# A change to a kernel

A Trainium2 kernel in Tile. Each change is traced through the code before it is run; then its result is given, and at the end why.

## The inputs

From the reference program:

~~~python
D_MODEL = 2048
BATCH = 1
SEQ = 256
DEPTH = 2
GRID_W = 64
CTX_LEN = 256
HEAD_DIM = 128
NA_HEADS = 8
NA_WIDTH = NA_HEADS * HEAD_DIM
NA_KH_MAX = 8
NA_KW = 16
S5_WIDTH = 1024
S5_GROUP = 16
S5_GROUPS = S5_WIDTH // S5_GROUP
S5_STATE = 64
DT_MIN = 1e-3
DT_MAX = 1e-1
GQA_HEADS = 16
GQA_KV_HEADS = 4
GQA_WIDTH = GQA_HEADS * HEAD_DIM
GQA_KV_WIDTH = GQA_KV_HEADS * HEAD_DIM
ROPE_THETA = 10000.0
Q_BLOCK = 128
EVEN_IN = 4 * NA_WIDTH + 2 * S5_WIDTH
EVEN_OUT = NA_WIDTH + S5_WIDTH
ODD_IN = 2 * GQA_WIDTH + 2 * GQA_KV_WIDTH
DN_ALPHA = (2 * DEPTH) ** 0.25
DN_BETA = (8 * DEPTH) ** -0.25
LN_EPS = 1e-6
RMS_EPS = 1e-6
kernel_name = "hybrid_natten_s5_gqa_flow_backbone"
~~~

The reference program's inputs, by name, type and shape:

~~~text
x: float32 [1, 256, 2048]
c: float32 [1, 2048]
ctx: float32 [1, 256, 2048]
c_ctx: float32 [2048]
ada_w: float32 [2, 2048, 6144]
ada_b: float32 [2, 6144]
ln_g: float32 [2, 2048]
ln_b: float32 [2, 2048]
ev_w_in: float32 [1, 2048, 6144]
ev_w_out: float32 [1, 2048, 2048]
na_rpb: float32 [1, 8, 15, 31]
s5_a_re: float32 [1, 2, 64, 64]
s5_a_im: float32 [1, 2, 64, 64]
s5_log_dt: float32 [1, 2, 64]
s5_b_re: float32 [1, 2, 64, 64, 16]
s5_b_im: float32 [1, 2, 64, 64, 16]
s5_c_re: float32 [1, 2, 64, 16, 64]
s5_c_im: float32 [1, 2, 64, 16, 64]
s5_d: float32 [1, 1024]
s5_glu_w: float32 [1, 1024, 1024]
s5_glu_b: float32 [1, 1024]
od_w_in: float32 [1, 2048, 5120]
od_w_out: float32 [1, 2048, 2048]
q_norm_g: float32 [1, 128]
k_norm_g: float32 [1, 128]
~~~

## The kernel

This version passes the check below. Parts that the changes do not touch are left out, as marked.

~~~python
import math
from contextlib import ExitStack
import numpy as np
import concourse.bass as bass
import concourse.tile as tile
from concourse import mybir
from concourse._compat import with_exitstack
from concourse.masks import make_identity
import concourse._compat as _compat
def _warn_once_fixed(msg, *args, **kwargs):
    kwargs.pop("level", None)
    pass
_compat.warn_once_per_call_stack = _warn_once_fixed
_compat.log.warn_once_per_call_stack = _warn_once_fixed
try:
    import concourse.bass as _b
    _b.log.warn_once_per_call_stack = _warn_once_fixed
except Exception:
    pass
F32 = mybir.dt.float32
F32R = mybir.dt.float32r
I32 = mybir.dt.int32
AF = mybir.ActivationFunctionType
OP = mybir.AluOpType
AX = mybir.AxisListType
P = 128
D = 2048
T = 256
NT = 512
KT = D // P
HD = 128
SCALE = HD ** -0.5
ALPHA = 4.0 ** 0.25
EV_IN = 6144
OD_IN = 5120
NAH = 8
G = 64
GH = 32
Q = 8
NC_ = NT // Q
LN_EPS = 1e-6
RMS_EPS = 1e-6
def dram(t, offset, ap):
    return bass.AP(tensor=t.tensor, offset=t.offset + offset, ap=ap)
class Clock:
    def __init__(self):
        self.t = {"pe": 0.0, "dve": 0.0, "act": 0.0, "dma": 0.0}
        self.last = ("pe", 0.0)
        self.ready = 0.0
    def now(self):
        return self.t["pe"]
    def add(self, e, cost):
        if e == "pe":
            self.t[e] += cost
        else:
            le, lt = self.last
            self.t[e] = max(self.t[e], self.t["pe"], lt if le != e else 0.0) + cost
        self.last = (e, self.t[e])
        self.ready = max(self.ready, self.t[e])
    def dma(self, words):
        self.t["dma"] = max(self.t["dma"], self.t["pe"]) + words * 4 / 300e3
        self.ready = max(self.ready, self.last[1] + 2.5, self.t["dma"] + 2.5)
def _free(ap):
    n = 1
    for d in ap.shape[1:]:
        n *= d
    return n
class Timed:
    def __init__(self, eng, kind, clock):
        self.eng, self.kind, self.clock = eng, kind, clock
# ... lines 71 to 98 left out
def backbone(ctx: ExitStack, tc: tile.TileContext, A, out):
    nc = tc.nc
    clock = Clock()
    V, S, PE = Timed(nc.vector, "dve", clock), Timed(nc.scalar, "act", clock), Timed(nc.tensor, "pe", clock)
    GP, SY = Timed(nc.gpsimd, "dma", clock), Timed(nc.sync, "dma", clock)
    const = ctx.enter_context(tc.tile_pool(name="const", bufs=1))
    small = ctx.enter_context(tc.tile_pool(name="small", bufs=3))
    wpool = ctx.enter_context(tc.tile_pool(name="wpool", bufs=3))
    bigp = ctx.enter_context(tc.tile_pool(name="bigp", bufs=1))
    mm = ctx.enter_context(tc.tile_pool(name="mm", bufs=2, space=bass.MemoryType.PSUM))
    bb = ctx.enter_context(tc.tile_pool(name="bb", bufs=6, space=bass.MemoryType.PSUM))
    dr = ctx.enter_context(tc.tile_pool(name="dr", bufs=1, space=bass.MemoryType.DRAM))
    ctx.enter_context(tc.manual_schedule())
    def bank():
        return bb.tile([P, 512], F32, name="b")
    def mbank():
        return mm.tile([P, 512], F32, name="m")
    def act(o, i, f=AF.Copy, **kw):
        return S.activation(o, i, f, **kw)
    ident = const.tile([P, P], F32, name="ident")
    make_identity(nc, ident)
    big_h = bigp.tile([P, KT, NT], F32R, name="big_h")
    big_l = bigp.tile([P, KT, NT], F32R, name="big_l")
    tabs = const.tile([P, 320], F32, name="tabs")
# ... lines 123 to 127 left out
    vrow = const.tile([nrow, P], F32, name="vrow")
# ... lines 129 to 133 left out
    vcol = const.tile([P, nrow], F32, name="vcol")
    V.tensor_copy(vcol, pv[:, :nrow])
    cst = const.tile([P, KT, 32], F32, name="cst")
    V.memset(cst, 0.0)
    cth = small.tile([P, 32], F32, name="cth")
    act(cth, vcol[:, 0:32], AF.Tanh, scale=0.5)
    chf = small.tile([P, 32], F32, name="chf")
# ... lines 141 to 144 left out
    oh4 = const.tile([4, 4, 32], F32, name="oh4")
    for j in range(4):
        V.tensor_copy(oh4[:, j], ident[:4, j:j + 1].to_broadcast([4, 32]))
    mod = [const.tile([P, 2, 2, KT], F32, name=f"mod{l}") for l in range(2)]
    class Stream:
        PIECE = 1024
        def __init__(self):
            self.jobs, self.raw, self.hi, self.tl = [], {}, {}, {}
            self.i = self.nl = self.nh = self.ns = 0
            self.q = SY
        def add(self, w, ld, k0, nk, c0, ncol):
            n = self.PIECE // ncol
            for k in range(k0, k0 + nk, n):
                self.jobs.append((w, ld, k, min(n, k0 + nk - k), c0, ncol))
        def load(self):
            w, ld, k0, nk, c0, ncol = self.jobs[self.nl]
            r = wpool.tile([P, self.PIECE], F32, name="wraw", bufs=4)
            self.q.dma_start(r[:, :nk * ncol].rearrange("p (k n) -> p k n", k=nk),
                         dram(w, k0 * P * ld + c0, [[ld, P], [P * ld, nk], [1, ncol]]))
            self.raw[self.nl] = r
            self.nl += 1
        def high(self):
            _, _, _, nk, _, ncol = self.jobs[self.nh]
            h = wpool.tile([P, self.PIECE], F32R, name="whi", bufs=4)
            act(h[:, :nk * ncol], self.raw[self.nh][:, :nk * ncol])
            self.hi[self.nh] = h
            self.nh += 1
        def low(self):
            _, _, _, nk, _, ncol = self.jobs[self.ns]
            n = nk * ncol
            r, h = self.raw.pop(self.ns), self.hi.pop(self.ns)
            l = wpool.tile([P, self.PIECE], F32R, name="wlo", bufs=3)
            V.tensor_sub(l[:, :n], r[:, :n], h[:, :n])
            self.tl[self.ns] = (h[:, :n].rearrange("p (k n) -> p k n", k=nk),
                                l[:, :n].rearrange("p (k n) -> p k n", k=nk))
            self.ns += 1
# ... lines 181 to 193 left out
        def get(self):
            self.fill()
            self.i += 1
            return self.tl.pop(self.i - 1)
    ws = Stream()
    W_IN, W_OUT, W_GLU = A["ev_w_in"], A["ev_w_out"], A["s5_glu_w"]
    X_IN, X_OUT = A["od_w_in"], A["od_w_out"]
    bg = []
    def background(g):
        bg.append([g, clock.now()])
        return bg[-1]
    def force(b, done=lambda: False):
        while b in bg and not done():
            clock.t["pe"] = max(clock.t["pe"], b[1])
            step(b)
    LEAD = 2.0
    def due(hint):
        if hint == "dve":
            return clock.t["dve"] - LEAD
        return clock.ready + 0.2
    def step(b):
        clock.ready = clock.now()
        clock.last = ("pe", clock.now())
        try:
            b[1] = due(next(b[0]))
        except StopIteration:
            bg.remove(b)
    def pump():
        more = True
        while more:
            more = False
            for b in list(bg):
                if b[1] <= clock.now():
                    step(b)
                    more = True
    def drain():
        while bg:
            b = min(bg, key=lambda b: b[1])
            clock.t["pe"] = max(clock.t["pe"], b[1])
            step(b)
    def seq(*gens):
        for g in gens:
            yield from g
    def mm3(ps, wh, wl, xh, xl, start, stop):
        PE.matmul(ps, wh, xh, start=start, stop=False)
        PE.matmul(ps, wh, xl, start=False, stop=False)
        PE.matmul(ps, wl, xh, start=False, stop=stop)
    def aform(t0, n, nk=KT, xh=None, xl=None):
        xh, xl = (big_h, big_l) if xh is None else (xh, xl)
        ps = mbank()
        for k in range(nk):
            if k % 8 == 0:
                wh, wl = ws.get()
            mm3(ps[:, :n], wh[:, k % 8, :], wl[:, k % 8, :], xh[:, k, t0:t0 + n], xl[:, k, t0:t0 + n],
                k == 0, k == nk - 1)
            if k % 2 == 1:
                pump()
        return ps
# ... lines 252 to 269 left out
    def ada_columns(l, s, ps, row, n, base):
        for q in range(n // P):
            PE.transpose(ps[:, q * P:(q + 1) * P], row[:, q * P:(q + 1) * P], ident)
    def rsqrt(y, v, n, tmp):
        yi = y.bitcast(I32)
        V.tensor_scalar(yi, v.bitcast(I32), 1, None, op0=OP.logical_shift_right)
        V.tensor_scalar(yi, yi, -1.0, float(0x5F3759DF), op0=OP.mult, op1=OP.add)
        for _ in range(4):
            V.tensor_mul(tmp, y, y)
            V.scalar_tensor_tensor(tmp, tmp, -0.5, v, op0=OP.mult, op1=OP.mult)
            V.scalar_tensor_tensor(y, tmp, 1.5, y, op0=OP.add, op1=OP.mult)
    NA_ACC = 6
    NKS = 5
    UB = 4 * 1024
# ... lines 284 to 317 left out
    Ud = dr.tile([1024, 512], F32, name="Ud")
    Yd = [dr.tile([P, 512], F32, name=f"Yd{m}") for m in range(8)]
    Bd = [dr.tile([P, 512], F32, name=f"Bd{m}") for m in range(8)]
    Gd = [dr.tile([P, 512], F32, name=f"Gd{m}") for m in range(8)]
    Kd = [dr.tile([P, 512], F32, name=f"Kd{m}") for m in range(NKS)]
    Vd = [dr.tile([P, 512], F32, name=f"Vd{m}") for m in range(8)]
    Nd = dr.tile([2, P, D], F32, name="Nd")
    Rd = dr.tile([NAH * 7, 64, 64], F32, name="Rd")
    class Slots:
        def __init__(self, n):
            self.n = n
        def take(self):
            while not self.n:
                clock.ready = clock.now() + 0.5
                yield
            self.n -= 1
        def give(self):
            self.n += 1
    def several(fs, width):
        live, fs = [], list(fs)
        while fs or live:
            while fs and len(live) < width:
                live.append([fs.pop(0), clock.t["dve"] - LEAD])
            b = min(live, key=lambda b: b[1])
            if b[1] <= clock.now():
                clock.ready = clock.now()
                clock.last = ("pe", clock.now())
                try:
                    b[1] = due(next(b[0]))
                except StopIteration:
                    live.remove(b)
            if live:
                b = min(live, key=lambda b: b[1])
            clock.ready = max(clock.now(), b[1])
            yield
    CG = math.sqrt(2.0 / math.pi)
    T5 = {}
    def s5_params(sp, pp):
        l8 = sp.tile([P, 2, 2, G], F32, name="l8")
        pe_t = sp.tile([P, 10, 2, G], F32, name="pe_t")
        bbar = sp.tile([P, 2, G + 1, 16], F32, name="bbar")
        cc = sp.tile([P, 2, G, 16], F32, name="cc")
        dcol = sp.tile([32, G], F32, name="dcol")
        zk = sp.tile([32, 8, 16], F32, name="zk")
        T5.update(l8=l8, pe_t=pe_t, bbar=bbar, cc=cc, dcol=dcol, zk=zk)
        ldt = pp.tile([P, G], F32, name="ldt")
        for k in range(2):
            GP.dma_start(ldt[64 * k:64 * k + 64], dram(A["s5_log_dt"], k * G, [[0, 64], [1, G]]))
        an = pp.tile([G, 2, 2, 64], F32, name="an")
        for s, nm in enumerate(("s5_a_re", "s5_a_im")):
            GP.dma_start(an[:, s], dram(A[nm], 0, [[64, G], [G * 64, 2], [1, 64]]))
        dn = pp.tile([G, 16], F32, name="dn")
        GP.dma_start(dn, dram(A["s5_d"], 0, [[16, G], [1, 16]]))
        bre, bim = cc[:, 0], cc[:, 1]
        dst = {"s5_b_re": bre, "s5_b_im": bim, "s5_c_re": cc[:, 0], "s5_c_im": cc[:, 1]}
        nat = {}
        def load_nat(nm):
            t = pp.tile([G, 2048], F32, name="nat")
            if "_b_" in nm:
                GP.dma_start(t.rearrange("g (k n) -> g k n", k=2),
                             dram(A[nm], 0, [[1024, G], [G * 1024, 2], [1, 1024]]))
            else:
                for k in range(2):
                    GP.dma_start(t.rearrange("g (c k p) -> g c k p", c=16, k=2)[:, :, k],
                                 dram(A[nm], k * G * 1024, [[1024, G], [64, 16], [1, 64]]))
            nat[nm] = t
        def params(nm):
            t = nat.pop(nm)
            for c8 in range(2):
                p = mbank()
                for c_ in range(8):
                    c = c8 * 8 + c_
                    src = t[:, c::16] if "_b_" in nm else t[:, c * P:(c + 1) * P]
                    PE.transpose(p[:, c_ * G:(c_ + 1) * G], src, ident[:G, :G])
                act(dst[nm][:, :, c8 * 8:c8 * 8 + 8], p.rearrange("p (c g) -> p g c", c=8))
        load_nat("s5_b_re")
        yield
        pa = mbank()
        for s in range(2):
            PE.transpose(pa[:, s * G:(s + 1) * G], an[:, s].rearrange("g k p -> g (k p)"), ident[:G, :G])
        PE.transpose(pa[:16, 128:192], dn, ident[:G, :G])
        am = pp.tile([P, 2, G], F32, name="am")
        act(am.rearrange("p s g -> p (s g)"), pa[:, :128])
        V.memset(dcol, 0.0)
        V.tensor_copy(dcol[:16], pa[:16, 128:192])
        V.memset(zk, 0.0)
        V.tensor_copy(zk[:16, 0], ident[:16, :16])
        V.memset(bbar[:, :, G], 0.0)
        ar, ai = am[:, 0], am[:, 1]
        yield
        params("s5_b_re")
        load_nat("s5_b_im")
        yield
        names = {}
        def tl(nm):
            if nm not in names:
                names[nm] = pp.tile([P, G], F32, name="d_" + nm)
            return names[nm]
        def ts(o, i, a, b=None, op0=OP.mult, op1=OP.add):
            if b is None:
                V.tensor_scalar(o, i, a, None, op0=op0)
            else:
                V.tensor_scalar(o, i, a, b, op0=op0, op1=op1)
        MAGIC = 12582912.0
        def vexp(o, x, ta, tb, tc2):
            ts(ta, x, -104.0, 88.8, OP.max, OP.min)
            ts(tb, ta, 1.4426950408889634, MAGIC)
            ts(tb, tb, -MAGIC, None, OP.add)
            ts(tb, tb, -127.0, 128.0, OP.max, OP.min)
            V.scalar_tensor_tensor(ta, tb, -0.693359375, ta, op0=OP.mult, op1=OP.add)
            V.scalar_tensor_tensor(ta, tb, 2.12194440e-4, ta, op0=OP.mult, op1=OP.add)
            ts(ta, ta, -0.4, 0.4, OP.max, OP.min)
            ts(tb, tb, MAGIC + 127.0, None, OP.add)
            ti = tb.bitcast(I32)
            V.tensor_scalar(ti, ti, 23, None, op0=OP.logical_shift_left)
            cs = [1.0 / 5040, 1.0 / 720, 1.0 / 120, 1.0 / 24, 1.0 / 6, 0.5, 1.0, 1.0]
            ts(tc2, ta, cs[0], cs[1])
            for c in cs[2:]:
                V.tensor_mul(tc2, tc2, ta)
                ts(tc2, tc2, c, None, OP.add)
            V.tensor_mul(o, tc2, tb)
        def vsincos(sn, cn, x, ta, tb, h):
            ts(ta, x, 1.0 / (2 * math.pi), MAGIC)
            ts(ta, ta, -MAGIC, None, OP.add)
            rest, prev = 2 * math.pi, x
            for i in range(4):
                c = np.array([rest], np.float32)
                if i < 3:
                    c = (c.view(np.uint32) & np.uint32(0xFFFFF000)).view(np.float32)
                c = float(c[0])
                rest -= c
                V.scalar_tensor_tensor(h, ta, -c, prev, op0=OP.mult, op1=OP.add)
                prev = h
            ts(h, h, 0.5, None)
            V.tensor_mul(ta, h, h)
            sc = [(-1) ** i / math.factorial(2 * i + 1) for i in range(7)]
            co = [(-1) ** i / math.factorial(2 * i) for i in range(8)]
            ts(tb, ta, sc[6], sc[5])
            for c in sc[4::-1]:
                V.tensor_mul(tb, tb, ta)
                ts(tb, tb, c, None, OP.add)
            V.tensor_mul(h, tb, h)
            ts(tb, ta, co[7], co[6])
            for c in co[5::-1]:
                V.tensor_mul(tb, tb, ta)
                ts(tb, tb, c, None, OP.add)
            V.scalar_tensor_tensor(sn, h, 2.0, tb, op0=OP.mult, op1=OP.mult)
            V.scalar_tensor_tensor(cn, h, -2.0, h, op0=OP.mult, op1=OP.mult)
            ts(cn, cn, 1.0, None, OP.add)
        vexp(tl("dt"), ldt, tl("t0"), tl("t1"), tl("t2"))
        yield
        V.tensor_mul(tl("x"), ar, tl("dt"))
        vexp(tl("mag"), tl("x"), tl("t0"), tl("t1"), tl("t2"))
        yield
        V.tensor_mul(tl("x"), ai, tl("dt"))
        vsincos(tl("sn"), tl("cn"), tl("x"), tl("t0"), tl("t1"), tl("t2"))
        yield
        params("s5_b_im")
        pw = pp.tile([P, 10, 2, G], F32, name="pw")
        V.memset(pw[:, 0, 0], 1.0)
        V.memset(pw[:, 0, 1], 0.0)
        V.tensor_mul(pw[:, 1, 0], tl("mag"), tl("cn"))
        V.tensor_mul(pw[:, 1, 1], tl("mag"), tl("sn"))
        den, nr, f = tl("t0"), tl("t1"), pp.tile([P, 2, G], F32, name="f")
        V.tensor_mul(den, ar, ar)
        V.tensor_mul(tl("t2"), ai, ai)
        V.tensor_add(den, den, tl("t2"))
        V.reciprocal(den, den)
        ni = pw[:, 1, 1]
        ts(nr, pw[:, 1, 0], -1.0, None, OP.add)
        V.tensor_mul(f[:, 0], nr, ar)
        V.tensor_mul(tl("t2"), ni, ai)
        V.tensor_add(f[:, 0], f[:, 0], tl("t2"))
        V.tensor_mul(f[:, 1], ni, ar)
        V.tensor_mul(tl("t2"), nr, ai)
        V.tensor_sub(f[:, 1], f[:, 1], tl("t2"))
        for s in range(2):
            V.tensor_mul(f[:, s], f[:, s], den)
        yield
        tp4 = pp.tile([P, 4, G], F32, name="tp4")
        def cpow(lo, cnt, by):
            s0 = lo - by
            xr, xi = pw[:, s0:s0 + cnt, 0], pw[:, s0:s0 + cnt, 1]
            yr = pw[:, by, 0][:, None, :].to_broadcast([P, cnt, G])
            yi = pw[:, by, 1][:, None, :].to_broadcast([P, cnt, G])
            t = tp4[:, :cnt]
            V.tensor_mul(pw[:, lo:lo + cnt, 0], xr, yr)
            V.tensor_mul(t, xi, yi)
            V.tensor_sub(pw[:, lo:lo + cnt, 0], pw[:, lo:lo + cnt, 0], t)
            V.tensor_mul(pw[:, lo:lo + cnt, 1], xr, yi)
            V.tensor_mul(t, xi, yr)
            V.tensor_add(pw[:, lo:lo + cnt, 1], pw[:, lo:lo + cnt, 1], t)
        cpow(2, 1, 1)
        cpow(3, 2, 2)
        cpow(5, 4, 4)
        cpow(9, 1, 1)
        yield
        for s in range(2):
            V.tensor_copy(l8[:, 0, s], pw[:, 8, 0])
        ts(l8[:, 1, 0], pw[:, 8, 1], -1.0, None)
        V.tensor_copy(l8[:, 1, 1], pw[:, 8, 1])
        V.tensor_copy(pe_t[:64], pw[:64])
        V.tensor_copy(pe_t[64:], pw[64:, ::-1])
        yield
        fr = f[:, 0, :, None].to_broadcast([P, G, 16])
        fi = f[:, 1, :, None].to_broadcast([P, G, 16])
        tb = pp.tile([P, G, 16], F32, name="tb")
        V.tensor_mul(bbar[:, 0, :G], bre, fr)
        V.tensor_mul(tb, bim, fi)
        V.tensor_sub(bbar[:, 0, :G], bbar[:, 0, :G], tb)
        yield
        V.tensor_mul(bbar[:, 1, :G], bim, fr)
        V.tensor_mul(tb, bre, fi)
        V.tensor_add(bbar[:, 1, :G], bbar[:, 1, :G], tb)
        load_nat("s5_c_re")
        yield
        params("s5_c_re")
        load_nat("s5_c_im")
        yield
        params("s5_c_im")
        yield
    def s5():
        l8, pe_t, bbar, cc, dcol, zk = (T5[n] for n in ("l8", "pe_t", "bbar", "cc", "dcol", "zk"))
        sp = s5p.enter_context(tc.tile_pool(name="sp", bufs=1, side="right", reuse_waits="tile"))
        St = sp.tile([P, NC_ + 1, 2, G], F32, name="St")
        V.memset(St[:, 0], 0.0)
        sub = ExitStack()
        def subpool(nm):
            sub.close()
            return sub.enter_context(tc.tile_pool(name=nm, bufs=1, side="right", reuse_waits="tile"))
        dp = subpool("s5d")
        pd_t = dp.tile([P, 8, 2, G], F32, name="pd_t")
        V.tensor_copy(pd_t[:64], pe_t[:64, 7::-1])
        V.tensor_copy(pd_t[64:], pe_t[64:, 9:1:-1])
        def load_u(pool, bt):
            u = pool.tile([P, 4, NC_], F32, name="ub", bufs=4)
            SY.dma_start(u, dram(Ud, bt * 4 * 16 * 512, [[64, P], [16 * 512, 4], [1, 64]]))
            return u
        def revj(a):
            return a.rearrange("p (b j) -> p b j", b=2)[:, :, ::-1]
        q_dd, q_dT = Slots(3), Slots(2)
        def drive(bt):
            gs = slice(4 * bt, 4 * bt + 4)
            yield from q_dd.take()
            U = load_u(dp, bt)
            d = dp.tile([P, 2, 4, 16, Q], F32, name="dd", bufs=3)
            t = dp.tile([P, 4, 16, Q], F32, name="dt_")
            b_ = [bbar[:, s, gs, :, None].to_broadcast([P, 4, 16, Q]) for s in range(2)]
            p_ = [pd_t[:, :, s, gs].rearrange("p i g -> p g i")[:, :, None, :].to_broadcast([P, 4, 16, Q])
                  for s in range(2)]
            V.tensor_mul(d[:, 0], b_[0], p_[0])
            V.tensor_mul(t, b_[1], p_[1])
            V.tensor_sub(d[:, 0], d[:, 0], t)
            V.tensor_mul(d[:, 1], b_[0], p_[1])
            V.tensor_mul(t, b_[1], p_[0])
            V.tensor_add(d[:, 1], d[:, 1], t)
            yield
            yield from q_dT.take()
            ps = [bank(), bank()]
            for g in range(4):
                for s in range(2):
                    o = ps[g // 2].rearrange("p (g s n) -> p g s n", g=2, s=2)[:, g % 2, s]
                    PE.transpose(o, d[:, s, g].rearrange("p c i -> p (c i)"), ident)
            dT = dp.tile([P, 4, 2, P], F32, name="dT", bufs=2)
            for i in range(2):
                act(dT[:, 2 * i:2 * i + 2].rearrange("p g s n -> p (g s n)"), ps[i])
            q_dd.give()
            yield
            pw_ = bank().rearrange("p (g s j) -> p g s j", g=4, s=2)
            for g in range(4):
                for s in range(2):
                    PE.matmul(pw_[:64, g, s], dT[:, g, s, :64], U[:, g], start=True, stop=True)
                    PE.matmul(pw_[64:, g, s].rearrange("p (b j) -> p b j", b=2), dT[:, g, s, 64:],
                              revj(U[:, g]), start=True, stop=True)
            act(St[:, 1:, :, gs].rearrange("p j s g -> p g s j"), pw_)
            q_dT.give()
            yield
        yield from several((drive(bt) for bt in range(16)), 4)
        cp = subpool("s5c")
        for j in range(NC_):
            t1 = cp.tile([P, 2, G], F32, name="sc1", bufs=2)
            t2 = cp.tile([P, 2, G], F32, name="sc2", bufs=2)
            V.tensor_mul(t1, St[:, j], l8[:, 0])
            V.tensor_mul(t2, St[:, j, ::-1], l8[:, 1])
            V.tensor_add(t1, t1, St[:, j + 1])
            V.tensor_add(St[:, j + 1], t1, t2)
            yield "dve" if j + 1 < NC_ else None
        for b in range(2):
            sv = St[64:, 32 * b:32 * b + 32]
            tmp = cp.tile([P, 16, 2, G], F32, name="rtmp")
            act(tmp[64:], sv[:, :16])
            act(sv[:, :16], sv[:, 31:15:-1])
            act(sv[:, 16:], tmp[64:, ::-1])
            yield
        kpl = subpool("s5k")
        q_e, q_kp, q_tt, q_ys = Slots(2), Slots(2), Slots(3), Slots(2)
        def outp(bt):
            gs = slice(4 * bt, 4 * bt + 4)
            yield from q_e.take()
            U = load_u(kpl, bt)
            e = kpl.tile([P, 2, 4, 10, 16], F32, name="ee", bufs=2)
            t = kpl.tile([P, 4, 10, 16], F32, name="et")
            c_ = [cc[:, s, gs, None, :].to_broadcast([P, 4, 10, 16]) for s in range(2)]
            p_ = [pe_t[:, :, s, gs].rearrange("p m g -> p g m")[:, :, :, None].to_broadcast([P, 4, 10, 16])
                  for s in range(2)]
            V.tensor_mul(e[:, 0], c_[0], p_[0])
            V.tensor_mul(t, c_[1], p_[1])
            V.tensor_sub(e[:, 0], e[:, 0], t)
            V.tensor_mul(e[:, 1], c_[0], p_[1])
            V.tensor_mul(t, c_[1], p_[0])
            V.scalar_tensor_tensor(e[:, 1], e[:, 1], -1.0, t, op0=OP.mult, op1=OP.subtract)
            di = kpl.tile([32, 4, 32], F32, name="di", bufs=2)
            V.tensor_mul(di, ident[:32, None, :32].to_broadcast([32, 4, 32]),
                         dcol[:, gs, None].to_broadcast([32, 4, 32]))
            yield
            yield from q_kp.take()
            k0 = bank()[:, :P]
            k1 = bank()[:, :P]
            bf = bbar.rearrange("p s g c -> p s (g c)")
            for g in range(4):
                PE.matmul(k0[32 * g:32 * g + 32], di[:, g], zk.rearrange("p m c -> p (m c)"),
                          start=True, stop=False, tile_position=(0, 32 * g))
            for s in range(2):
                for g in range(4):
                    c0 = (4 * bt + g) * 16
                    PE.matmul(k0[32 * g:32 * g + 32], bf[:64, s, c0:c0 + 32],
                              e[:64, s, g, 0:8].rearrange("p m c -> p (m c)"),
                              start=False, stop=s == 1, tile_position=(0, 32 * g))
                for g in range(4):
                    c0 = (4 * bt + g) * 16
                    PE.matmul(k1[32 * g:32 * g + 32], bf[64:, s, c0:c0 + 32],
                              e[64:, s, g, 2:10].rearrange("p m c -> p (m c)"),
                              start=s == 0, stop=s == 1, tile_position=(64, 32 * g))
            kp = kpl.tile([P, 240], F32, name="kp", bufs=2)
            act(kp[:, 112:], k0)
            act(kp[:, :112], k1[:, :112])
            V.tensor_add(kp[:, 112:128], kp[:, 112:128], k1[:, 112:])
            py = bank()[:, :256].rearrange("p (g j) -> p g j", g=4)
            for g in range(4):
                for s in range(2):
                    PE.matmul(py[:, g], e[:, s, g, 1:9].rearrange("p m c -> p (m c)"), St[:, :NC_, s, 4 * bt + g],
                              start=(g == 0 and s == 0), stop=False, skip_group_check=True)
            q_e.give()
            yield
            yield from q_tt.take()
            tt = kpl.tile([P, 4, P], F32, name="tt", bufs=3)
            for g in range(4):
                SY.dma_start(tt[:, g], bass.AP(tensor=kp.tensor, offset=kp.offset + 32 * g * 240 + 112,
                                               ap=[[240, 16], [-16, 8], [1, P]]))
            q_kp.give()
            yield
            yield from q_ys.take()
            for g in range(4):
                PE.matmul(py[:, g], tt[:, g], U[:, g], start=False, stop=True, skip_group_check=True)
            ys = kpl.tile([P, 4, NC_], F32, name="ys", bufs=2)
            yt = kpl.tile([P, 4, NC_], F32, name="yt", bufs=2)
            act(ys, py)
            act(yt, py, AF.Square)
            V.tensor_scalar(yt, yt, 0.044715, 1.0, op0=OP.mult, op1=OP.add)
            V.tensor_mul(yt, yt, ys)
            q_tt.give()
            yield
            act(yt, yt, AF.Tanh, scale=CG)
            act(ys, ys, scale=0.5)
            V.scalar_tensor_tensor(ys, yt, 1.0, ys, op0=OP.add, op1=OP.mult)
            yield
            for g in range(4):
                SY.dma_start(dram(Yd[bt // 2], ((bt % 2) * 4 + g) * 16 * 512, [[64, 8], [512, 16], [1, 64]]), ys[:, g])
            q_ys.give()
            yield
        yield from several((outp(bt) for bt in range(16)), 4)
        sub.close()
    s5t = ExitStack()
    tb5 = s5t.enter_context(tc.tile_pool(name="tb5", bufs=1))
    pp5 = ExitStack()
    pp = pp5.enter_context(tc.tile_pool(name="pp5", bufs=1))
    with tc.tile_pool(name="st", bufs=1, side="right", reuse_waits="tile") as st:
        NB, BK, BC = 8, 2, 256
        xs, ap_, when = {}, {}, {}
        b4 = {}
        def load_x(b):
            t = st.tile([P, 4, BC], F32, name="xs", bufs=2)
            for i, a in enumerate((A["ctx"], A["x"])):
                SY.dma_start(t[:, 2 * i:2 * i + 2, :],
                             dram(a, b * BC, [[D, P], [P * D, 2], [1, BC]]))
            xs[b] = t
        def load_ada(n):
            b, kq = divmod(n, 4)
            if b == NB:
                return
            if kq == 0:
                load_x(b)
                b4[b] = st.tile([4, P], F32, name="b4", bufs=2)
                for s in range(2):
                    GP.dma_start(b4[b][2 * s:2 * s + 2], dram(adb, s * D + b * BC, [[P, 2], [1, P]]))
            t = st.tile([P, 4, 2, BC], F32, name="adp", bufs=4)
            clock.ready = 0.0
            for s in range(2):
                SY.dma_start(t[:, :, s, :], dram(adw, kq * 4 * P * 3 * D + s * D + b * BC,
                                                 [[3 * D, P], [P * 3 * D, 4], [1, BC]]))
            ap_[n], when[n] = t, clock.ready
        apsum = {}
        def ada_piece(n):
            b, kq = divmod(n, 4)
            if b == NB:
                return
            clock.t["pe"] = max(clock.t["pe"], when[n])
            if kq == 0:
                apsum[b] = mbank()
            ps, t = apsum[b], ap_.pop(n)
            for k in range(4):
                for j in range(4):
                    PE.matmul(ps[32 * j:32 * j + 32, :P], cst[:, kq * 4 + k, :],
                              t[:, k, j // 2, (j % 2) * P:(j % 2) * P + P],
                              start=(kq == 0 and k == 0), stop=False, tile_position=(0, 32 * j))
            if kq == 3:
                for j in range(4):
                    PE.matmul(ps[32 * j:32 * j + 32, :P], oh4[:, j], b4[b],
                              start=False, stop=True, tile_position=(0, 32 * j))
            load_ada(n + 4)
        def ada_done(b):
            ps = apsum.pop(b)
            row = st.tile([P, P], F32, name="arow")
            act(row, ps[:, :P])
            pt = mbank()
            PE.transpose(pt[:, :P], row, ident)
            ptv = pt[:, :P].rearrange("p (s h v) -> p s v h", s=2, h=2)[:, :, 0:2]
            V.tensor_copy(mod[0][:, 0, :, 2 * b:2 * b + 2], ptv[:, 0])
            V.tensor_scalar(mod[0][:, 1, :, 2 * b:2 * b + 2], ptv[:, 1], 1.0, None, op0=OP.add)
        def make_h(b):
            for kk in range(BK):
                kt = BK * b + kk
                ps = mbank()
                for t in range(4):
                    PE.transpose(ps[:, t * P:(t + 1) * P], xs[b][:, t, kk * P:(kk + 1) * P], ident)
                hf = st.tile([P, NT], F32, name="hf")
                for v, o in ((1, 0), (0, T)):
                    act(hf[:, o:o + T], ps[:, o:o + T], AF.Identity, scale=mod[0][:, 1, v, kt:kt + 1],
                        bias=mod[0][:, 0, v, kt:kt + 1])
                V.tensor_copy(big_h[:, kt, :], hf)
                V.tensor_sub(big_l[:, kt, :], hf, big_h[:, kt, :])
        acc = [bank() for _ in range(NA_ACC)]
        def first(b, i, wh, wl):
            ct = i % 4
            for k in range(BK):
                kt = BK * b + k
                mm3(acc[i], wh[:, k, ct * P:(ct + 1) * P], wl[:, k, ct * P:(ct + 1) * P],
                    big_h[:, kt, :], big_l[:, kt, :], kt == 0, kt == KT - 1)
        for n in range(4):
            load_ada(n)
        ws.q = GP
        for n in range(4):
            ada_piece(n)
        s5b = background(s5_params(tb5, pp))
        ws.fill()
        for b in range(NB):
            ada_done(b)
            make_h(b)
            for i in range(NA_ACC):
                if i % 2 == 0:
                    ada_piece(4 * (b + 1) + i // 2)
                if i % 4 == 0:
                    w = ws.get()
                first(b, i, *w)
                pump()
            ada_piece(4 * (b + 1) + 3)
        ws.q = SY
    force(s5b)
    pp5.close()
    ph1 = ExitStack()
    Ad = [dr.tile([2, D], F32, name=f"Ad{l}") for l in range(2)]
    uvp = ExitStack()
    uev = uvp.enter_context(tc.tile_pool(name="uev", bufs=2, side="right", reuse_waits="tile"))
    def u_out(m, ps):
        up = uev.tile([P, Q, NC_], F32, name="up")
        act(up, ps.rearrange("p (j i) -> p i j", i=Q))
        GP.dma_start(Ud[m * P:(m + 1) * P, :], up.rearrange("p i j -> p (i j)"))
    for m in range(NA_ACC):
        u_out(m, acc[m])
    for m in range(NA_ACC, 8):
        u_out(m, aform(0, NT))
    uvp.close()
    clock.t["pe"] = max(clock.t.values())
    ev = ph1.enter_context(tc.tile_pool(name="ev", bufs=1, side="right", reuse_waits="tile"))
    def twosilu(o, ps):
        th = ev.tile([P, NT], F32, name="th")
        act(th[:, :ps.shape[1]], ps, AF.Tanh, scale=0.5)
        V.scalar_tensor_tensor(o, th[:, :ps.shape[1]], 1.0, ps, op0=OP.add, op1=OP.mult)
    s5p = ExitStack()
    background(s5())
    for m in range(24 + NKS):
        ps = aform(0, NT)
        gt = ev.tile([P, NT], F32, name="gt")
        if m < 16:
            twosilu(gt, ps)
        else:
            act(gt, ps)
        GP.dma_start((Bd + Gd + Vd + Kd)[m], gt)
    drain()
    s5p.close()
    s5t.close()
    ph1.close()
    ap2 = ctx.enter_context(tc.tile_pool(name="ap2", bufs=2, reuse_waits="tile"))
    ada_have = set()
    def ada_quad(l, s):
        bt = ap2.tile([4, 2, 256], F32, name="abias", bufs=1)
        GP.dma_start(bt, dram(adb, l * 3 * D + s * D, [[256, 4], [1024, 2], [1, 256]]))
        ps = bank()
        tiles, when = {}, {}
        def load(n):
            if n < 2 * KT:
                k, i = divmod(n, 2)
                tiles[n] = ap2.tile([P, 1024], F32, name="aw", bufs=3)
                clock.ready = 0.0
                SY.dma_start(tiles[n], dram(adw, (l * D + k * P) * 3 * D + s * D + i * 1024, [[3 * D, P], [1, 1024]]))
                when[n] = clock.ready
        load(0)
        load(1)
        for n in range(2 * KT):
            k, i = divmod(n, 2)
            load(n + 2)
            clock.ready = when[n]
            yield
            t = tiles.pop(n)
            for j in range(4):
                PE.matmul(ps[32 * j:32 * j + 32, i * 256:i * 256 + 256], cst[:, k, :], t[:, j * 256:j * 256 + 256],
                          start=n == 0, stop=False, tile_position=(0, 32 * j), skip_group_check=True)
        for j in range(4):
            PE.matmul(ps[32 * j:32 * j + 32], oh4[:, j], bt.rearrange("j i n -> j (i n)"), start=False, stop=True,
                      tile_position=(0, 32 * j), skip_group_check=True)
        if s == 2:
            row = ap2.tile([P, 512], F32, name="arow2", bufs=1)
            act(row, ps)
            yield
            for j in range(4):
                SY.dma_start(dram(Ad[l], j * 256, [[D, 2], [1024, 2], [1, 256]]),
                             row[32 * j:32 * j + 2].rearrange("p (i n) -> p i n", i=2))
            yield
        else:
            row = ap2.tile([P, 512], F32, name="arow2", bufs=1)
            act(row, ps)
            yield
            pt = bank()
            for q in range(4):
                PE.transpose(pt[:, q * P:(q + 1) * P], row[:, q * P:(q + 1) * P], ident)
            ptv = pt.rearrange("p (i q j v) -> p i q j v", i=2, q=2, j=4)
            for v in range(2):
                for i in range(2):
                    V.tensor_scalar(mod[l][:, s, v, 8 * i:8 * i + 8].rearrange("p (j q) -> p q j", j=4),
                                    ptv[:, i, :, :, v], float(s), None, op0=OP.add)
            yield
        ada_have.add((l, s))
    adab = background(seq(ada_quad(0, 2), ada_quad(1, 0), ada_quad(1, 1)))
    zs = ExitStack()
    gbp = zs.enter_context(tc.tile_pool(name="gbp", bufs=1, side="right", reuse_waits="tile"))
    gb = gbp.tile([P, 8, NT], F32, name="gb")
    def perm(a):
        return a.rearrange("p (i j) -> p j i", i=Q)
    with tc.tile_pool(name="glu", bufs=1, side="right", reuse_waits="tile") as gp:
        zf = gp.tile([P, 8, NT], F32, name="zf")
        zh = gp.tile([P, 8, NT], F32R, name="zh")
        zl = gp.tile([P, 8, NT], F32R, name="zl")
        for m in range(8):
            SY.dma_start(zf[:, m], Yd[m])
            act(zh[:, m].rearrange("p (j i) -> p j i", i=Q), perm(zf[:, m]))
            V.tensor_sub(*(a[:, m].rearrange("p (j i) -> p j i", i=Q) if a is not zf else perm(a[:, m]) for a in (zl, zf, zh)))
        gg = {}
        gbh = const.tile([P, 8], F32, name="gbh")
        V.tensor_scalar(gbh, vcol[:, 64:72], 0.5, None, op0=OP.mult)
        for m in range(8):
            gg[m] = gp.tile([P, NT], F32, name="gg", bufs=2)
            SY.dma_start(gg[m], Bd[m])
            ps = aform(0, NT, 8, zh, zl)
            th = gp.tile([P, NT], F32, name="gth")
# ... lines 892 to 895 left out
    zap = zs.enter_context(tc.tile_pool(name="zap", bufs=1, side="right", reuse_waits="tile"))
    za = zap.tile([P, NAH, NT], F32, name="za")
    att = ph2.enter_context(tc.tile_pool(name="att", bufs=1, side="right", reuse_waits="tile"))
    zpad = att.tile([56, P], F32, name="zpad")
# ... lines 900 to 902 left out
    def load_bias(h):
        t = att.tile([P, 2, T], F32, name="bias", bufs=1)
        for qt in range(2):
            for r in range(2):
                SY.dma_start(t[64 * r:64 * r + 64, qt].rearrange("p (k c) -> p k c", k=4),
                             dram(Rd, (h * 7 + 3 - 2 * qt - r) * 4096, [[64, 64], [4096, 4], [1, 64]]))
        return t
    def hilo(o, ps, n=512, bufs=1):
        h = att.tile([P, 512], F32R, name=o + "h", bufs=bufs)
        l = att.tile([P, 512], F32R, name=o + "l", bufs=bufs)
        act(h[:, :n], ps)
        V.tensor_sub(l[:, :n], ps, h[:, :n])
        return h, l
    def softmax_pt(pt, n, name):
        h = att.tile([P, 512], F32R, name=name + "h", bufs=1)
        l = att.tile([P, 512], F32R, name=name + "l", bufs=1)
        act(h, pt)
        V.tensor_sub(l, pt, h)
        return h.rearrange("p (k q) -> p k q", k=2), l.rearrange("p (k q) -> p k q", k=2)
    def na_head(h, q, k):
        (qh, ql), (kh, kl) = q, k
        bias = load_bias(h)
        gl = att.tile([P, NT], F32, name="gl")
        SY.dma_start(gl, Gd[h])
        vT = att.tile([P, NT], F32, name="vT")
# ... lines 928 to 945 left out
        pr = att.tile([P, 2, NT], F32, name="pr")
        pr2 = att.tile([P, 2, T], F32, name="pr2")
        mx = att.tile([P, 4], F32, name="mx", bufs=2)
        sm = att.tile([P, 4], F32, name="sm", bufs=2)
# ... lines 950 to 992 left out
    def gate_bcast(l, v, dst):
        SY.dma_start(dst, dram(Ad[l], v * D, [[0, P], [1, D]]))
    scored = set()
    prev = None
    for h in range(NAH):
        if h < NKS:
            kf = att.tile([P, NT], F32, name="kf0")
# ... lines 1000 to 1021 left out
    op = ph3.enter_context(tc.tile_pool(name="op", bufs=1, side="right", reuse_waits="tile"))
    gate = op.tile([P, 2, D], F32, name="gate0")
# ... lines 1024 to 1026 left out
    def norm_stats(tt_, st_, mv, n):
        for t in range(2):
            V.bn_aggr(mv[:, t], st_[:, t])
        ve = small.tile([P, 2], F32, name="ve")
        rs = small.tile([P, 2], F32, name="rs")
        tm = small.tile([P, 2], F32, name="tm")
        V.tensor_scalar(ve, mv[:, :, 1], LN_EPS, None, op0=OP.add)
        rsqrt(rs, ve, 2, tm)
        return rs
    def layer0_half(hf):
        src = (A["ctx"], A["x"])[hf]
        v = 1 - hf
        t = op.tile([P, 2, D], F32, name="t0", bufs=2)
        st_ = op.tile([P, 2, 8, 6], F32, name="st0", bufs=2)
        for n in range(8):
            cs = slice(n * 256, n * 256 + 256)
            xp = op.tile([P, 2, 256], F32, name="xp", bufs=2)
# ... lines 1044 to 1050 left out
    def norm_h1(hf, t, st_):
        v = 1 - hf
        mv = op.tile([P, 2, 2], F32, name="mv", bufs=2)
# ... lines 1054 to 1059 left out
        for k2 in range(8):
# ... lines 1061 to 1065 left out
            hx = op.tile([P, 2, T], F32, name="hx", bufs=2)
# ... lines 1067 to 1076 left out
    a1 = const.tile([P, 2, KT], F32, name="a1")
    b1 = const.tile([P, 2, KT], F32, name="b1")
# ... lines 1079 to 1090 left out
    l1 = ph4.enter_context(tc.tile_pool(name="l1", bufs=1, side="right", reuse_waits="tile"))
    kTh = l1.tile([P, 4, NT], F32R, name="kTh")
    kTl = l1.tile([P, 4, NT], F32R, name="kTl")
    vh = l1.tile([P, 4, 512], F32R, name="vh")
    vl = l1.tile([P, 4, 512], F32R, name="vl")
    grows = l1.tile([P, 2, P], F32, name="grows")
    for i, nm in enumerate(("q_norm_g", "k_norm_g")):
        SY.dma_start(grows[:, i], dram(A[nm], 0, [[0, P], [1, P]]))
    rc = l1.tile([P, 2, 2, P], F32, name="rc")
    rs_ = l1.tile([P, 2, 2, P], F32, name="rs_")
# ... lines 1101 to 1107 left out
    w1 = ph5.enter_context(tc.tile_pool(name="w1", bufs=2, side="right", reuse_waits="tile"))
    def rms(ps4):
        sq = w1.tile([P, 2, 2, P], F32, name="sq", bufs=1).rearrange("p a b d -> p (a b) d")
        act(sq, ps4, AF.Square)
        ss = w1.tile([P, 4], F32, name="ss")
        V.tensor_reduce(ss, sq, axis=AX.X, op=OP.add)
        V.tensor_scalar(ss, ss, 1.0 / HD, RMS_EPS, op0=OP.mult, op1=OP.add)
        r = w1.tile([P, 4], F32, name="rr")
        tm = w1.tile([P, 4], F32, name="rt")
        rsqrt(r, ss, 4, tm)
        return r
    def rope(o, x, i):
        tb = w1.tile([P, 2, 2, P], F32, name="sq", bufs=1)
        for t in range(2):
            c = rc[:, i, t, None, :].to_broadcast([P, 2, P])
            V.tensor_mul(o[:, t], x[:, t], c)
            sw = x[:, t].rearrange("p h (a d) -> p h a d", a=2)[:, :, ::-1]
            V.tensor_mul(tb[:, t].rearrange("p h (a d) -> p h a d", a=2), sw,
                         rs_[:, i, t, None, :].rearrange("p h (a d) -> p h a d", a=2).to_broadcast([P, 2, 2, 64]))
        V.tensor_add(o, o, tb)
    def k_done(hf, n, ps):
        p4 = ps.rearrange("p t (h d) -> p (t h) d", h=2)
        r = rms(p4)
        kn = w1.tile([P, 4, P], F32, name="kn")
        V.tensor_mul(kn, p4, r[:, :, None].to_broadcast([P, 4, P]))
        kf = w1.tile([P, 2, 2, P], F32, name="kf")
# ... lines 1134 to 1159 left out
    w1 = ph4.enter_context(tc.tile_pool(name="w2", bufs=2, side="right", reuse_waits="tile"))
    background(ada_quad(1, 2))
    def l1_pair(hp, qp, gl):
# ... lines 1163 to 1167 left out
        qh = w1.tile([P, 512], F32R, name="qh", bufs=1)
        ql = w1.tile([P, 512], F32R, name="ql", bufs=1)
# ... lines 1170 to 1173 left out
        def head(h):
# ... lines 1175 to 1181 left out
            pr = w1.tile([P, 2, NT], F32, name="pr1")
            mx = w1.tile([P, 2], F32, name="mx1")
            sm = w1.tile([P, 2], F32, name="sm1")
# ... lines 1185 to 1195 left out
            for kk in range(2):
# ... lines 1197 to 1201 left out
                ph = w1.tile([P, 2, T], F32R, name=f"ph{kk}")
                pl_ = w1.tile([P, 2, T], F32R, name=f"pl{kk}")
# ... lines 1204 to 1213 left out
            zt = w1.tile([P, T], F32, name="zt", bufs=1)
# ... lines 1215 to 1217 left out
            yield
        yield from several((head(h) for h in range(2)), 2)
    taken = set()
    prev = None
    for hp in range(8):
        ps = bform(T)
        r = rms(ps.rearrange("p t (h d) -> p (t h) d", h=2))
        qs = w1.tile([P, 4], F32, name="qs")
        V.tensor_scalar(qs, r, SCALE, None, op0=OP.mult)
        force(prev, lambda: hp - 1 in taken)
        qf = w1.tile([P, 2, 2, P], F32, name="qf", bufs=1)
        rope(qf, ps.rearrange("p t (h d) -> p t h d", h=2), 0)
        gl = []
        for h in range(2):
            pg = aform(T, T)[:, :T]
            th = w1.tile([P, T], F32, name="th1", bufs=1)
            act(th, pg, AF.Tanh, scale=0.5)
            g_ = w1.tile([P, T], F32, name=f"gl1{h}")
# ... lines 1236 to 1241 left out
    with tc.tile_pool(name="fin", bufs=1, side="right", reuse_waits="tile") as fp:
        gate1 = fp.tile([P, D], F32, name="gate1")
        gate_bcast(1, 0, gate1)
        t = fp.tile([P, 2, D], F32, name="t1")
        st_ = fp.tile([P, 2, 8, 6], F32, name="st1")
        for n in range(8):
            cs = slice(n * 256, n * 256 + 256)
            xp = fp.tile([P, 2, 256], F32, name="xp1", bufs=2)
            GP.dma_start(xp, dram(Nd, n * 256, [[D, P], [P * D, 2], [1, 256]]))
            gbr = fp.tile([P, 2, 256], F32, name="gbr", bufs=2)
# ... lines 1252 to 1260 left out
        gf = fp.tile([P, 2, D], F32, name="gf")
        GP.dma_start(gf[:, 0], dram(A["ln_g"], D, [[0, P], [1, D]]))
        GP.dma_start(gf[:, 1], dram(A["ln_b"], D, [[0, P], [1, D]]))
        mv = fp.tile([P, 2, 2], F32, name="mv1")
# ... lines 1265 to 1273 left out
_INS = ["x", "c", "ctx", "c_ctx", "ada_w", "ada_b", "ln_g", "ln_b", "ev_w_in", "ev_w_out", "na_rpb",
        "s5_a_re", "s5_a_im", "s5_log_dt", "s5_b_re", "s5_b_im", "s5_c_re", "s5_c_im", "s5_d",
        "s5_glu_w", "s5_glu_b", "od_w_in", "od_w_out", "q_norm_g", "k_norm_g"]
_OUTS = [((1, 256, 2048), "float32")]
def _constants():
    qc = np.arange(128) % 64
    c0 = np.clip(qc - 8, 0, 48)[:, None]
    kc = np.arange(64)[None, :]
    neg = np.where((kc >= c0) & (kc < c0 + 16), 0.0, -1e30).astype(np.float32)
    t = np.arange(256)
    inv = (np.float32(10000.0) ** (-np.arange(32, dtype=np.float32) / np.float32(32))).astype(np.float32)
    ang = np.concatenate([(t // 64).astype(np.float32)[:, None] * inv,
                          (t % 64).astype(np.float32)[:, None] * inv], -1)
    cs = [f(ang.astype(np.float64)).astype(np.float32).reshape(2, 128, 64).transpose(1, 0, 2).reshape(128, 128)
          for f in (np.cos, np.sin)]
    return np.ascontiguousarray(np.concatenate([neg] + cs, 1).astype(np.float32))
def kernel(**inputs):
    import concourse.bacc as _bacc
    from concourse.bass_utils import run_bass_kernel_spmd as _run
    nc = _bacc.Bacc("TRN2", target_bir_lowering=False, num_devices=1)
    arrays, args = {}, {}
    for name in _INS:
        a = np.ascontiguousarray(inputs[name])
        arrays[f"in_{name}_dram"] = a
        args[name] = nc.dram_tensor(f"in_{name}_dram", a.shape, mybir.dt.from_np(a.dtype), kind="ExternalInput").ap()
    a = _constants()
    arrays["in_consts_dram"] = a
    args["consts"] = nc.dram_tensor("in_consts_dram", a.shape, F32, kind="ExternalInput").ap()
    (shape, dtype), = _OUTS
    out = nc.dram_tensor("out_0_dram", shape, mybir.dt.from_np(np.dtype(dtype)), kind="ExternalOutput").ap()
# ... lines 1304 to 1308 left out
~~~

## The check

Each version is built for the chip and then run in the instruction-level simulator with its race detector on. The run must end, and the outputs must be finite and agree with the reference within bounds. A version can fail by a data race, a semaphore race, a deadlock, NaN or inf, wrong values, a read of memory that it has not written, or a refusal by the build. The simulator fills memory that was never written with NaN and refuses most reads of bytes that still belong to an earlier tile. Tile gives a tile its slot at its first write; tiles of one tag take their slots in the order in which the code first writes them, while other ready work may be reordered; a deadlock over slots is found when the kernel is built. The race detector takes semaphore waits and drains, with what follows from them, as order. Queue order serves between TensorE's matmuls and transposes, except in the row-tile case below; on another engine it does not order a compute instruction's write after an earlier compute instruction's read, whatever the distance. It also counts as data races, when nothing orders them, two engines on one PSUM bank and 32-partition quadrant, reads included; two matmuls from different row tiles of one tiling mode into one bank and quadrant; and two Pool instructions in which different Q7 cores both read or both write the same 16 partitions, the cores being counted from each operand's start partition. A wait on an engine's compute instruction covers its earlier compute instructions. Most reads of SBUF or PSUM bytes last written under another tensor's name are refused, padding included.

## Change 1, to the kernel above

~~~diff
--- before.py
+++ after.py
@@ -559,7 +559,6 @@
         def drive(bt):
             gs = slice(4 * bt, 4 * bt + 4)
             yield from q_dd.take()
-            U = load_u(dp, bt)
             d = dp.tile([P, 2, 4, 16, Q], F32, name="dd", bufs=3)
             t = dp.tile([P, 4, 16, Q], F32, name="dt_")
             b_ = [bbar[:, s, gs, :, None].to_broadcast([P, 4, 16, Q]) for s in range(2)]
@@ -573,6 +572,7 @@
             V.tensor_add(d[:, 1], d[:, 1], t)
             yield
             yield from q_dT.take()
+            U = load_u(dp, bt)
             ps = [bank(), bank()]
             for g in range(4):
                 for s in range(2):
@@ -592,7 +592,7 @@
             act(St[:, 1:, :, gs].rearrange("p j s g -> p g s j"), pw_)
             q_dT.give()
             yield
-        yield from several((drive(bt) for bt in range(16)), 4)
+        yield from several((drive(bt) for bt in range(16)), 6)
         cp = subpool("s5c")
         for j in range(NC_):
             t1 = cp.tile([P, 2, G], F32, name="sc1", bufs=2)
@@ -610,11 +610,10 @@
             act(sv[:, 16:], tmp[64:, ::-1])
             yield
         kpl = subpool("s5k")
-        q_e, q_kp, q_tt, q_ys = Slots(2), Slots(2), Slots(3), Slots(2)
+        q_e, q_kp, q_py, q_tt, q_ys = Slots(2), Slots(2), Slots(4), Slots(3), Slots(2)
         def outp(bt):
             gs = slice(4 * bt, 4 * bt + 4)
             yield from q_e.take()
-            U = load_u(kpl, bt)
             e = kpl.tile([P, 2, 4, 10, 16], F32, name="ee", bufs=2)
             t = kpl.tile([P, 4, 10, 16], F32, name="et")
             c_ = [cc[:, s, gs, None, :].to_broadcast([P, 4, 10, 16]) for s in range(2)]
@@ -631,6 +630,7 @@
                          dcol[:, gs, None].to_broadcast([32, 4, 32]))
             yield
             yield from q_kp.take()
+            yield from q_py.take()
             k0 = bank()[:, :P]
             k1 = bank()[:, :P]
             bf = bbar.rearrange("p s g c -> p s (g c)")
@@ -660,6 +660,7 @@
             q_e.give()
             yield
             yield from q_tt.take()
+            U = load_u(kpl, bt)
             tt = kpl.tile([P, 4, P], F32, name="tt", bufs=3)
             for g in range(4):
                 SY.dma_start(tt[:, g], bass.AP(tensor=kp.tensor, offset=kp.offset + 32 * g * 240 + 112,
@@ -676,6 +677,7 @@
             V.tensor_scalar(yt, yt, 0.044715, 1.0, op0=OP.mult, op1=OP.add)
             V.tensor_mul(yt, yt, ys)
             q_tt.give()
+            q_py.give()
             yield
             act(yt, yt, AF.Tanh, scale=CG)
             act(ys, ys, scale=0.5)
@@ -685,7 +687,7 @@
                 SY.dma_start(dram(Yd[bt // 2], ((bt % 2) * 4 + g) * 16 * 512, [[64, 8], [512, 16], [1, 64]]), ys[:, g])
             q_ys.give()
             yield
-        yield from several((outp(bt) for bt in range(16)), 4)
+        yield from several((outp(bt) for bt in range(16)), 8)
         sub.close()
     s5t = ExitStack()
     tb5 = s5t.enter_context(tc.tile_pool(name="tb5", bufs=1))
~~~

### Trace

1. The hunks in order.
   - Drive: `U = load_u(dp, bt)` moves from after `q_dd.take()` to after `q_dT.take()` (tag `ub`, bufs=4, pool `s5d`).
   - Drive: the width of `several` goes from 4 to 6.
   - Outp: a new `q_py = Slots(4)` appears, and the load after `q_e.take()` goes away.
   - Outp: `q_py.take()` follows `q_kp.take()`, ahead of the banks `k0`, `k1`, `py` (tag `b`, 6 PSUM banks).
   - Outp: `load_u(kpl, bt)` now follows `q_tt.take()`.
   - Outp: `q_py.give()` follows `q_tt.give()`, and the width goes from 4 to 8.
   - No shape, bufs count or DMA pattern changes, so the space is unchanged.

2. Is `U` bound and written before its first read? In drive its first read is `PE.matmul(pw_[:64, g, s], dT[:, g, s, :64], U[:, g]...)`, two stages after the load. In outp it is `PE.matmul(py[:, g], tt[:, g], U[:, g]...)`, after the next yield. Nothing between the old and new places names `U`. The bytes come from `Ud`, filled by `u_out` before `background(s5())`.

3. Can drive outrun `ub`, `dd` or `dT` at width 6? On the first trips bt 0, 1, 2 take `q_dd` and 3, 4, 5 poll. Bt 0 and 1 take `q_dT` and load; bt 2 waits with its `d` held. `q_dd.give()` comes after the transposes that read `d` are issued, so a fourth `dd` reuses a slot whose readers are already in program order. `q_dT.give()` follows the matmuls reading `dT` and `U`, so at most 2 of 4 `ub` are open. A middle trip, bt 8, sees the same counts; the last, bt 15, waits only on earlier holders. The tile `dt_` is used up within one step.

4. Banks in drive: the two `ps` banks are written and evacuated in one step, and `pw_` likewise in the next. None stays open over a yield, so width 6 adds no held bank.

5. Can outp hold too many banks? `py` opens with `start=(g == 0 and s == 0)` and is read by `act(ys, py)` two stages later, so it spans yields. Width 8 alone could have left more than four open. With `q_py` at 4, the fourth taker finds 3 held `py`, then adds `k0`, `k1` and its own: 3 + 3 = 6 of 6. A fifth waits in `take` before touching `bank()`. The give comes after both `act` reads of `py` are issued. `aform` uses the `mm` pool, `acc` was read by `u_out`, and `ada_quad` starts after `drain()`. Width 4 already allowed four open `py`.

6. Would another accumulation upset an open `py`? The Trainium skill, on PSUM, states that a first matmul clears the written-bits of its own 2 KiB bank over the quadrants it writes. Two live tiles never share a bank, so the closing `start=False` matmuls still add to the sums in `py`.

7. Can the slots lock each other in Python? The order is e, kp, py, tt, ys. A task waiting for `q_py` holds e and kp; the four `py` holders need only tt and ys. The three tt holders need ys, and a ys holder reaches `q_ys.give()` with no further take. Holding kp while waiting blocks only later tasks. Polling sets `clock.ready = clock.now() + 0.5`, and `due` adds 0.2, so `several` moves to another task and `drain` advances the clock.

8. Do outp's other tags hold at width 8? `ee` and `di` (2 each) stay under `q_e`, given after their last matmul. `kp` (2) is under `q_kp`, given after the four `tt` DMAs. `tt` (3) and the moved `ub` (4) are under `q_tt`, so 3 `ub` at most. `ys` and `yt` (2) are under `q_ys`, given after the stores. No open tile waits for a reader issued later.

9. Does a changed order of bt matter? `St[:, 1:, :, gs]` and the parts of `Yd` are disjoint by bt; the scan starts only after all sixteen drives finish. On SY the moved load precedes the `tt` DMAs. It needs only `Ud` and an old `ub` slot, whose reader is already issued, so no cycle arises there. Lines of `fill` and `call` are left out.

10. Weighing: the riskiest new access is the fourth `py` with `k0` and `k1` beside it, filling all six banks; `Slots(4)`, taken before `bank()` and given after both reads, closes it. What remains is a slot assignment stricter than a count of free banks, which would show as a build deadlock. The forecast is a pass.

Verdict before the run: it passes the check (chance of passing: 87 in 100).

### Result

The version passed the check.

## Why change 1 passed

A near version deadlocked:

~~~text
DeadlockException: Deadlock detected!
Tile ys_5140 (needed by I-5142, InstActivation from kernel.py::75) is waiting for a slot of tag 'ys' (without tag= or offset=, a tile's tag is its name) of pool 's5k' (bufs=2); all of that tag's slots are held by ys_4843, ys_4888.
Tile ub_5021 (needed by I-5022, InstDMACopy from kernel.py::75) is waiting for a slot of tag 'ub' (without tag= or offset=, a tile's tag is its name) of pool 's5k' (bufs=4); all of that tag's slots are held by ub_4542, ub_4746, ub_4821, ub_4962.
[cut]
~~~

From that version to this one:

~~~diff
--- before.py
+++ after.py
@@ -560,5 +560,4 @@
             gs = slice(4 * bt, 4 * bt + 4)
             yield from q_dd.take()
-            U = load_u(dp, bt)
             d = dp.tile([P, 2, 4, 16, Q], F32, name="dd", bufs=3)
             t = dp.tile([P, 4, 16, Q], F32, name="dt_")
@@ -574,4 +573,5 @@
             yield
             yield from q_dT.take()
+            U = load_u(dp, bt)
             ps = [bank(), bank()]
             for g in range(4):
@@ -615,5 +615,4 @@
             gs = slice(4 * bt, 4 * bt + 4)
             yield from q_e.take()
-            U = load_u(kpl, bt)
             e = kpl.tile([P, 2, 4, 10, 16], F32, name="ee", bufs=2)
             t = kpl.tile([P, 4, 10, 16], F32, name="et")
@@ -662,4 +661,5 @@
             yield
             yield from q_tt.take()
+            U = load_u(kpl, bt)
             tt = kpl.tile([P, 4, P], F32, name="tt", bufs=3)
             for g in range(4):
~~~

The tight place is tag `ub` of pool `s5k`, with four slots, and the SY queue that its loads share with the `tt` loads and the `Yd` stores. `yield from q_tt.take()` now stands before `U = load_u(kpl, bt)`, and `q_tt.give()` follows the matmuls that read `U`. With `Slots(3)` at most three `ub` tiles are open, so a new load takes a slot whose readers the code has already issued.

In the near version the load followed `q_e.take()`. `q_e.give()` comes long before the last read of `U`, so four tasks holding `q_py` plus two still holding `q_e` could open six `ub` tiles at width 8. Its message shows a fifth tile without a slot: `ub_5021` waits while `ub_4542`, `ub_4746`, `ub_4821` and `ub_4962` hold all four slots. Likely its load blocks SY ahead of the `tt` loads that the holders' matmuls need, and ahead of the stores that would free `ys_4843` and `ys_4888`, so `ys_5140` waits too.

The deciding rule is the code's slot count together with the slot order stated for the check, under the written order that `tc.manual_schedule()` keeps on every engine, SY included. In the starting kernel the early load stood too; width 4 against four slots protected it.

On a chip. No chip run of this version is shown, and a pass in the simulator leaves that open.

The trace in hindsight. The forecast was right. Steps 8 and 9 decided it: "3 `ub` at most" recounts to three under `Slots(3)`, and the moved load needs only a slot whose reader is already issued. Step 2 is false in "two stages after the load": in drive one `yield` separates the new load from the matmul that reads `U`. Nothing rested on that count. Step 10 names the PSUM banks as the riskiest access; the near version, which already had `Slots(4)` for `q_py`, failed on `ub` and `ys` instead. Step 10 is also false in calling the fourth `py` with `k0` and `k1` beside it a new access: at width 4 three tasks holding `q_tt` and a fourth opening its banks could already fill all six, and step 5 itself says that width 4 allowed four open `py`. The result settles step 10's doubt about a stricter slot assignment: the build found no deadlock. Step 9 noted that lines of `fill` and `call` are left out, without resting on them.

To carry over. When interleaved tasks are widened, count for each tag the tiles open between first write and last read, using the `take` and `give` that enclose both. If that exceeds `bufs`, check whether the blocked load sits on a queue ahead of transfers that the slot holders still need.
